# A change to a kernel

A Trainium2 kernel in Tile. Each change is traced through the code before it is run; then its result is given, and at the end why.

## The inputs

From the reference program:

~~~python
D_MODEL = 1024
BATCH = 1
SEQ = 256
DEPTH = 1
HEAD_DIM = 64
SB_HEADS = 8
SB_WIDTH = SB_HEADS * HEAD_DIM
RWKV_HEADS = 8
RWKV_WIDTH = RWKV_HEADS * HEAD_DIM
DECAY_RANK = 64
ICLR_RANK = 64
GATE_RANK = 128
RWKV_COLS = 3 * RWKV_WIDTH + DECAY_RANK + ICLR_RANK + GATE_RANK
IN_COLS = 3 * SB_WIDTH + RWKV_COLS + 2 * D_MODEL
PLE_DIM = 256
N_EXPERTS = 32
TOP_K = 4
EXPERT_HIDDEN = D_MODEL
SWIGLU_LIMIT = 7.0
SWIGLU_ALPHA = 1.702
Q_BLOCK = 128
MOE_BLOCK = 256
RMS_EPS = 1e-5
GN_EPS = 64e-5
kernel_name = "hybrid_stickbreak_rwkv7_moe_block"
_drawn_inputs = setup_inputs
def setup_inputs(seed: int = 0) -> dict:
    key = jax.random.key(seed)
    ks = jax.random.split(key, 32)
    L, D, E, F = DEPTH, D_MODEL, N_EXPERTS, EXPERT_HIDDEN
    nrm = lambda k, shape, s: jax.random.normal(k, shape, jnp.float32) * s
    return {
        "x": nrm(ks[0], (BATCH, SEQ, D), 1.0),
        "p": nrm(ks[1], (L, BATCH, SEQ, PLE_DIM), 1.0),
        "mix_norm_g": 1.0 + nrm(ks[2], (L, D), 0.02),
        "w_in": nrm(ks[3], (L, D, IN_COLS), D ** -0.5),
        "rwkv_mu": jax.random.uniform(ks[4], (L, RWKV_COLS), jnp.float32),
        "rwkv_w0": jax.random.uniform(ks[5], (L, RWKV_WIDTH), jnp.float32, -4.0, 1.0),
        "rwkv_w_up": nrm(ks[6], (L, DECAY_RANK, RWKV_WIDTH), 0.5 * DECAY_RANK ** -0.5),
        "rwkv_a0": nrm(ks[7], (L, RWKV_WIDTH), 0.1),
        "rwkv_a_up": nrm(ks[8], (L, ICLR_RANK, RWKV_WIDTH), ICLR_RANK ** -0.5),
        "rwkv_g_up": nrm(ks[9], (L, GATE_RANK, RWKV_WIDTH), GATE_RANK ** -0.5),
        "rwkv_k_k": 0.85 + nrm(ks[10], (L, RWKV_WIDTH), 0.05),
        "rwkv_k_a": 1.0 + nrm(ks[11], (L, RWKV_WIDTH), 0.05),
        "rwkv_r_k": nrm(ks[12], (L, RWKV_HEADS, HEAD_DIM), 0.1),
        "rwkv_lnx_w": 1.0 + nrm(ks[13], (L, RWKV_WIDTH), 0.02),
        "rwkv_lnx_b": nrm(ks[14], (L, RWKV_WIDTH), 0.01),
        "w_out_a": nrm(ks[15], (L, SB_WIDTH, D), SB_WIDTH ** -0.5),
        "w_out_b": nrm(ks[16], (L, RWKV_WIDTH, D), RWKV_WIDTH ** -0.5),
        "w_out": nrm(ks[17], (L, D, D), D ** -0.5),
        "ffn_norm_g": 1.0 + nrm(ks[18], (L, D), 0.02),
        "router_w": nrm(ks[19], (L, D, E), D ** -0.5),
        "router_b": nrm(ks[20], (L, E), 0.01),
        "exp_w1": nrm(ks[21], (L, E, D, 2 * F), D ** -0.5),
        "exp_b1": nrm(ks[22], (L, E, 2 * F), 0.01),
        "exp_w2": nrm(ks[23], (L, E, F, D), F ** -0.5),
        "exp_b2": nrm(ks[24], (L, E, D), 0.01),
        "ple_norm_g": 1.0 + nrm(ks[25], (L, D), 0.02),
        "ple_gate_w": nrm(ks[26], (L, D, D), D ** -0.5),
        "ple_proj_w": nrm(ks[27], (L, PLE_DIM, D), PLE_DIM ** -0.5),
        "final_norm_g": 1.0 + nrm(ks[28], (D,), 0.02),
    }
def setup_inputs(seed=0):
    import zlib
    import numpy as np
    out = dict(_drawn_inputs(seed))
    spreads = {}
    factors = {'rwkv_lnx_w': 2.733,
     'rwkv_lnx_b': 8.764,
     'exp_b1': 8.0,
     'exp_b2': 8.0,
     'ple_norm_g': 47.72,
     'final_norm_g': 7.513}
    for name, (base, spread) in spreads.items():
        noise = np.random.default_rng([zlib.crc32(name.encode()), seed]).standard_normal(out[name].shape)
        drawn = base * np.exp(spread * noise) if base else spread * noise
        out[name] = __import__('jax').numpy.asarray(drawn.astype(out[name].dtype))
    for name, factor in factors.items():
        out[name] = (out[name] * factor).astype(out[name].dtype)
    return out
~~~

## The kernel

This version passes the check below. Parts that the changes do not touch are left out, as marked.

~~~python
import math
from contextlib import ExitStack
import concourse.bass as bass
import concourse.tile as tile
from concourse import mybir
from concourse.bass import ds
from concourse._compat import with_exitstack
F32 = mybir.dt.float32
F32R = mybir.dt.float32r
I32 = mybir.dt.int32
U32 = mybir.dt.uint32
AF = mybir.ActivationFunctionType
OP = mybir.AluOpType
AX = mybir.AxisListType
PSUM = bass.MemoryType.PSUM
P = 128
D = 1024
KT = 8
S = 256
TB = 2
NE = 32
TOPK = 4
CAP = 64
SBW = 512
GN_EPS = 64e-5
# ... lines 26 to 32 stand in the diff
    tc: tile.TileContext,
    x, p, mix_norm_g, w_in, rwkv_mu, rwkv_w0, rwkv_w_up, rwkv_a0, rwkv_a_up,
    rwkv_g_up, rwkv_k_k, rwkv_k_a, rwkv_r_k, rwkv_lnx_w, rwkv_lnx_b,
    w_out_a, w_out_b, w_out, ffn_norm_g, router_w, router_b,
    exp_w1, exp_b1, exp_w2, exp_b2, ple_norm_g, ple_gate_w, ple_proj_w,
    final_norm_g, out,
    dbg=None, stop=99,
):
    nc = tc.nc
    V, A, G, PE = nc.vector, nc.scalar, nc.gpsimd, nc.tensor
    if dbg is None:
        dbg = lambda name, ap_: None
# ... lines 45 to 48 left out
    cst = ctx.enter_context(tc.tile_pool(name="cst", bufs=1))
    stream = ctx.enter_context(tc.tile_pool(name="stream", bufs=2))
    small = ctx.enter_context(tc.tile_pool(name="small", bufs=2))
    def mm(o, l, r, start, stop):
        PE.matmul(o, l, r, start=start, stop=stop)
    pro = ExitStack()
    gpool = pro.enter_context(tc.tile_pool(name="gpool", bufs=1, side="right"))
    apB = pro.enter_context(tc.tile_pool(name="apB", bufs=1, side="right"))
    apool_cm = ExitStack()
    ap_ = apool_cm.enter_context(tc.tile_pool(name="apool", bufs=1))
    x_sb = ap_.tile([P, TB, D], F32, tag="AR", name="x_sb")
    xv = x.rearrange("(tb q) d -> q tb d", q=P)
    for tb in range(TB):
# ... lines 62 to 65 left out
    def put_rows(key, ap, n):
        COL[key] = row[0]
        (A if key == "mix" else G).dma_start(prow[row[0]:row[0] + n, :], ap.rearrange("(n q) -> n q", q=P))
# ... lines 69 to 72 left out
    put_rows("a0", rwkv_a0[0], 4)
    put_rows("kk", rwkv_k_k[0], 4)
    put_rows("ka", rwkv_k_a[0], 4)
    put_rows("rk", rwkv_r_k[0].rearrange("h n -> (h n)"), 4)
    put_rows("lw", rwkv_lnx_w[0], 4)
    put_rows("lb", rwkv_lnx_b[0], 4)
    put_rows("ple", ple_norm_g[0], 8)
    put_rows("ffn", ffn_norm_g[0], 8)
    NROW = row[0]
    assert NROW == 66
    def load_piece(src, shape, pool=None):
# ... lines 84 to 92 stand in the diff
                wl.rearrange("q (a b) -> q a b", b=shape[1]))
    w_in_v = w_in.rearrange("(kt q) c -> q kt c", q=P)
    d0 = ap_.tile([P, P], F32, tag="d0", name="d0")
    G.iota(d0, pattern=[[1, P]], base=0, channel_multiplier=-1,
           allow_small_or_imprecise_dtypes=True)
    ident = cst.tile([P, P], F32, name="ident")
    V.tensor_scalar(ident, d0, 0.0, None, op0=OP.is_equal)
    ones = cst.tile([P, P], F32, name="ones")
    V.memset(ones, 1.0)
    triu = cst.tile([P, P], F32, name="triu")
    V.tensor_scalar(triu, d0, 0.0, None, op0=OP.is_gt)
    iota64 = cst.tile([P, 2, CAP], F32, name="iota64")
    G.iota(iota64, pattern=[[0, 2], [1, CAP]], base=1, channel_multiplier=0,
           allow_small_or_imprecise_dtypes=True)
    iota32 = cst.tile([P, NE], F32, name="iota32")
    G.iota(iota32, pattern=[[1, NE]], base=0, channel_multiplier=0,
           allow_small_or_imprecise_dtypes=True)
    i2 = cst.tile([P, CAP], F32, name="i2")
    V.tensor_tensor(i2, ident[:, 0:64], ident[:, 64:128], op=OP.add)
# ... lines 112 to 114 left out
    V.tensor_copy(identr, ident)
    tri_ge = ap_.tile([P, P], F32, tag="tri_ge", name="tri_ge")
    V.tensor_scalar(tri_ge, d0, 0.0, None, op0=OP.is_le)
# ... lines 118 to 124 left out
    V.tensor_tensor(rowi, rowi, coli, op=OP.bitwise_xor)
# ... lines 126 to 128 left out
    V.tensor_scalar(blk, xg, 64.0, None, op0=OP.is_lt)
    ltm = ap_.tile([P, P], F32, tag="e6", name="ltm")
    V.tensor_scalar(ltm, d0, 0.0, None, op0=OP.is_lt)
    V.tensor_tensor(xg, xg, ltm, op=OP.mult)
# ... lines 133 to 135 left out
    for l in range(6):
        V.tensor_tensor(lvl[:, l, :], lvl[:, l, :], lvl[:, l + 1, :], op=OP.subtract)
    V.tensor_tensor(lvl, lvl, ident.unsqueeze(1).to_broadcast([P, 7, P]), op=OP.add)
# ... lines 139 to 142 left out
    V.tensor_scalar(hge, hsel, 0.0, None, op0=OP.is_ge)
    V.scalar_tensor_tensor(hsel, hsel, 64.0, hge, op0=OP.is_lt, op1=OP.mult)
    pps_cm = ExitStack()
    pps = pps_cm.enter_context(tc.tile_pool(name="pps", bufs=2, space=PSUM))
    def bank(tag, bufs):
        return pps.tile([P, 512], F32, tag=tag, name=tag, bufs=bufs)
    def rstd_of(ss, n, scale, eps, tag):
        ms = small.tile([P, n], F32, tag=tag + "m", name=tag + "m")
        V.tensor_scalar(ms, ss, scale, eps, op0=OP.mult, op1=OP.add)
        r = small.tile([P, n], F32, tag=tag + "r", name=tag + "r")
        G.tensor_tensor(r, ms, nhalf[:, 0:n], op=OP.pow)
        return r
    def norm_T(src, junk, gcols, hH, hL, tag):
        ss = small.tile([P, TB], F32, tag="nss", name="nss")
        for tb in range(TB):
            A.activation(junk[tb], src[:, tb, :], AF.Square, accum_out=ss[:, tb:tb + 1])
        rs = rstd_of(ss, TB, 1.0 / D, RMS_EPS, "n")
        for tb in range(TB):
            if tb == 0:
                V.tensor_scalar(junk[tb], src[:, tb, :], rs[:, tb:tb + 1], None, op0=OP.mult)
            else:
                A.activation(junk[tb], src[:, tb, :], AF.Copy, scale=rs[:, tb:tb + 1])
        for k2 in range(4):
            ps = bank(tag, 2)
            for i in range(2):
                for tb in range(TB):
                    kt = 2 * k2 + i
                    PE.transpose(ps[:, i * 256 + tb * 128:i * 256 + (tb + 1) * 128],
                                 junk[tb][:, kt * P:(kt + 1) * P], ident)
            for i in range(2):
                kt = 2 * k2 + i
                pv = ps[:, i * 256:(i + 1) * 256]
                A.activation(hH[:, kt, :], pv, AF.Copy, scale=gcols[:, kt:kt + 1])
                V.scalar_tensor_tensor(hL[:, kt, :], pv, gcols[:, kt:kt + 1], hH[:, kt, :].bitcast(F32),
                                       op0=OP.mult, op1=OP.subtract)
    pc = cst.tile([P, NROW], F32, name="pc")
    psp = bank("z", 2)
    PE.transpose(psp[:, 0:NROW], prow, ident[0:NROW, 0:NROW])
    V.tensor_copy(pc, psp[:, 0:NROW])
    def col(key, i=0, n=1):
        return pc[:, COL[key] + i:COL[key] + i + n]
    omu = ap_.tile([P, 14], F32, tag="omu", name="omu")
    V.tensor_scalar(omu, col("mu", 0, 14), -1.0, 1.0, op0=OP.mult, op1=OP.add)
    oka = ap_.tile([P, 4], F32, tag="oka", name="oka")
    V.tensor_scalar(oka, col("ka", 0, 4), -1.0, 1.0, op0=OP.mult, op1=OP.add)
    def z_T(w, ps):
        wh, wl = w
        for i in range(2):
            o = ps[:, i * 256:(i + 1) * 256]
            cs = slice(i * P, (i + 1) * P)
            for kt in range(KT):
                mm(o, wh[:, kt, cs], hTH[:, kt, :], kt == 0, False)
                mm(o, wh[:, kt, cs], hTL[:, kt, :], False, False)
                mm(o, wl[:, kt, cs], hTH[:, kt, :], False, kt == KT - 1)
                if kt % 4 == 3:
                    yield 0
    def z_tok(w, ps, lH, lL):
        wh, wl = w
        for tb in range(TB):
            o = ps[:, tb * 256:(tb + 1) * 256]
            ts_ = slice(tb * P, (tb + 1) * P)
            for kt in range(KT):
                mm(o, lH[:, kt, ts_], wh[:, kt, :], kt == 0, False)
                mm(o, lL[:, kt, ts_], wh[:, kt, :], False, False)
                mm(o, lH[:, kt, ts_], wl[:, kt, :], False, kt == KT - 1)
                if kt % 4 == 3:
                    yield 0
    def run(gen):
        for _ in gen:
            pass
    def e4(tag):
        return ap_.tile([P, 4, S], F32, tag=tag, name="t_" + tag)
    def flat(t):
        return t.rearrange("q a b -> q (a b)")
    def lerp(ps, dst, m):
        for i in range(2):
            mu = col("mu", m + i)
            pv = ps[:, i * 256:(i + 1) * 256]
            A.activation(dst[:, i, :], pv, AF.Copy, scale=omu[:, m + i:m + i + 1])
            V.scalar_tensor_tensor(dst[:, i, 1:S], pv[:, 0:S - 1], mu, dst[:, i, 1:S],
                                   op0=OP.mult, op1=OP.add)
# ... lines 224 to 230 left out
    def load_next():
        if pos[0] < len(plan):
# ... lines 233 to 240 left out
            st_q.append((load_piece(src, sh), sh))
    def split_next():
        if pos[1] < len(plan):
            pos[1] += 1
            st, sh = st_q.pop(0)
# ... lines 246 to 252 left out
    for _ in range(2):
# ... lines 254 to 266 left out
    ps = bank("z", 2)
# ... lines 268 to 274 left out
        ps = bank("z", 2)
# ... lines 276 to 278 left out
    sg = e4("e4")
    a_t = e4("e5")
    g_t = e4("e6")
    for which in range(3):
        for c in range(2):
            ps = bank("r", 2)
            for i in range(2):
                j = 2 * c + i
                o = ps[:, i * 256:(i + 1) * 256]
                cs = slice(j * P, (j + 1) * P)
# ... lines 289 to 315 left out
    V.tensor_tensor(sg, Lm, sg, op=OP.subtract)
# ... lines 317 to 319 left out
    A.activation(Dk, Lm, AF.Exp, scale=-CDEC)
    Di = e4("e10")
    A.activation(Di, Lm, AF.Exp, scale=CDEC)
    sv = small.tile([P, 4], F32, tag="sv", name="sv")
    A.activation(sv, svx, AF.Exp, scale=-CDEC)
    Dp = e4("e7")
    A.activation(Dp, sg, AF.Exp, scale=-CDEC)
    dbg("@kk", None)
    pss = bank("r", 2)
    for tb in range(TB):
# ... lines 330 to 338 left out
        for tb in range(TB):
# ... lines 340 to 348 left out
        ps = bank("z", 2)
# ... lines 350 to 369 left out
    V.tensor_tensor(kp, kp, k_t, op=OP.mult)
    AR = ap_.tile([P, 4, 2, S], F32, tag="AR", name="AR")
    V.scalar_tensor_tensor(AR[:, :, 0, :], kkn, -1.0, Dp, op0=OP.mult, op1=OP.mult)
    V.tensor_tensor(a_t, kkn, a_t, op=OP.mult)
    V.tensor_tensor(AR[:, :, 1, :], r_t, Dk, op=OP.mult)
    V.tensor_tensor(a_t, a_t, Di, op=OP.mult)
    Bt = a_t
    Kt = Di
    V.tensor_tensor(Kt, kp, Di, op=OP.mult)
# ... lines 379 to 387 left out
    def rwkv_chain():
        gram = {}
        MT, T, TT, X = {}, {}, {}, {}
        for tb in range(TB):
            dbg(f"@gram{tb}", None)
            MT[tb] = ap_.tile([P, 8, P], F32R, tag=("e7", "e14")[tb], name="MT")
            for h in range(8):
                j, pp = divmod(h, 2)
                rows = slice(pp * 64, pp * 64 + 64)
                cs = slice(tb * P, (tb + 1) * P)
# ... lines 398 to 410 left out
        for tb in range(TB):
# ... lines 412 to 440 left out
        for tb in range(TB):
# ... lines 442 to 484 left out
        for tb in range(TB):
# ... lines 486 to 552 left out
        pss = bank("t", 4)
        for tb in range(TB):
# ... lines 555 to 561 left out
        V.tensor_tensor(yc, yc, g_t, op=OP.mult)
# ... lines 563 to 580 left out
        ps = bank("z", 2)
# ... lines 582 to 588 left out
    def att_pair(j, qc, kc, vc):
# ... lines 590 to 592 left out
        t = ap_.tile([P, 2, 384], F32, tag="at", name="at", bufs=1)
        for pp in range(2):
            rows = slice(pp * 64, pp * 64 + 64)
# ... lines 596 to 600 left out
        A.activation(t, t, AF.Exp, scale=-1.0)
        A.activation(t, t, AF.Ln, bias=1.0)
        V.scalar_tensor_tensor(t, z, 0.0, t, op0=OP.max, op1=OP.add)
# ... lines 604 to 621 left out
        ps = bank("r", 2)
# ... lines 623 to 654 left out
    def outproj(key, yH, yL):
        for c in range(2):
            dbg("@oproj", None)
            wh, wl = next_w()
            for c2 in range(2):
                ps = bank("z", 2)
                for i in range(2):
                    o = ps[:, i * 256:(i + 1) * 256]
                    cs = slice((2 * c2 + i) * P, (2 * c2 + i + 1) * P)
                    for j in range(4):
                        mm(o, wh[:, j, cs], yH[:, j, :], j == 0, False)
                        mm(o, wh[:, j, cs], yL[:, j, :], False, False)
                        mm(o, wl[:, j, cs], yH[:, j, :], False, j == 3)
                    yield 0
                gt = gates[key, 2 * c + c2]
                V.tensor_tensor(flat(gt), flat(gt), ps, op=OP.mult)
    def fill_gen():
        box = []
        for n in qkv(0, box):
            yield n
# ... lines 675 to 677 left out
        for n in mix(chain(att_pair(0, *box), att_pair(1, *box)), rest):
            yield n
        for n in rest:
            yield n
        for n in qkv(1, qkv1):
            yield n
        rest = chain(gate_chunk(("b", 0)), gate_chunk(("b", 1)), gate_chunk(("b", 2)), gate_chunk(("b", 3)))
        for n in mix(chain(att_pair(2, *qkv1), att_pair(3, *qkv1)), rest):
            yield n
        for n in rest:
            yield n
        for n in outproj("a", yaH, yaL):
            yield n
    fill = fill_gen()
    for n in rwkv_chain():
        for _ in range(n):
            next(fill, None)
# ... lines 695 to 697 left out
    apool_cm.close()
    ex = ctx.enter_context(tc.tile_pool(name="ex", bufs=1, reuse_waits="tile"))
    acc = ex.tile([P, TB, D], F32, name="acc")
    for tb in range(TB):
        nc.sync.dma_start(acc[:, tb, :], xv[:, tb, :])
    gB = ex.tile([P, D], F32, tag="y", name="gB", bufs=3)
    nc.sync.dma_start(gB, ffn_norm_g[0:1, :].partition_broadcast(P))
    rb = ex.tile([P, NE], F32, name="rb")
    nc.sync.dma_start(rb, router_b[0:1, :].partition_broadcast(P))
    rw = ex.tile([P, KT, NE], F32, name="rw")
    nc.sync.dma_start(rw, router_w[0].rearrange("(kt q) e -> q kt e", q=P))
    V.tensor_tensor(rw, rw, col("ffn", 0, 8).unsqueeze(2).to_broadcast([P, KT, NE]), op=OP.mult)
    mH, mL = [], []
    for c in range(4):
        ga, gb = gates["a", c], gates["b", c]
        V.tensor_tensor(ga, ga, gb, op=OP.add)
        mH.append(gpool.tile([P, 2, S], F32R, tag=f"gm1_{2 * c}", name=f"mH{c}"))
        mL.append(gpool.tile([P, 2, S], F32R, tag=f"gm1_{2 * c + 1}", name=f"mL{c}"))
        A.activation(mH[c], ga, AF.Copy)
        V.tensor_tensor(mL[c], ga, mH[c].bitcast(F32), op=OP.subtract)
    dbg("@wout", None)
    xT = ex.tile([P, KT, S], F32, tag="gu", name="xT")
    xg = [ex.tile([P, D], F32, tag="y", name="xg", bufs=3) for _ in range(TB)]
    ss4 = small.tile([P, TB, 4], F32, tag="ss4", name="ss4")
    lgp = bank("r", 2)
    def after(c):
        pst = bank("t", 4)
        for i in range(2):
            for tb in range(TB):
                PE.transpose(pst[:, i * 256 + tb * P:i * 256 + (tb + 1) * P],
                             acc[:, tb, (2 * c + i) * P:(2 * c + i + 1) * P], ident)
        A.activation(flat(xT[:, 2 * c:2 * c + 2, :]), pst, AF.Copy)
    for c in range(4):
        ps = bank("z", 2)
        cs = slice(c * 256, (c + 1) * 256)
        wh, wl = next_w()
        for tb in range(TB):
            o = ps[:, tb * 256:(tb + 1) * 256]
            ts_ = slice(tb * P, (tb + 1) * P)
            for kt in range(KT):
                lH, lL = mH[kt // 2][:, kt % 2, ts_], mL[kt // 2][:, kt % 2, ts_]
                mm(o, lH, wh[:, kt, :], kt == 0, False)
                mm(o, lL, wh[:, kt, :], False, False)
                mm(o, lH, wl[:, kt, :], False, kt == KT - 1)
        V.tensor_tensor(acc[:, :, cs], acc[:, :, cs], ps.rearrange("q (a b) -> q a b", b=256), op=OP.add)
        for tb in range(TB):
            sqj = ex.tile([P, 256], F32, tag="sqj", name="sqj")
            A.activation(sqj, acc[:, tb, cs], AF.Square, accum_out=ss4[:, tb, c:c + 1])
            G.tensor_tensor(xg[tb][:, cs], acc[:, tb, cs], gB[:, cs], op=OP.mult)
# ... lines 747 to 749 left out
    dbg("x1", acc)
    dbg("@route", None)
    ss = small.tile([P, TB], F32, tag="nss", name="ss2")
    V.tensor_reduce(ss, ss4, axis=AX.X, op=OP.add)
    rs = rstd_of(ss, TB, 1.0 / D, RMS_EPS, "n")
    for tb in range(TB):
        for kt in range(KT):
            mm(lgp[:, tb * NE:(tb + 1) * NE], xT[:, kt, tb * P:(tb + 1) * P], rw[:, kt, :], kt == 0, kt == KT - 1)
    lg = ex.tile([P, TB, NE], F32, name="lg")
    mx = ex.tile([P, TB, 8], F32, name="mx")
    ix = ex.tile([P, TB, 8], U32, name="ix")
    for tb in range(TB):
        V.scalar_tensor_tensor(lg[:, tb, :], lgp[:, tb * NE:(tb + 1) * NE], rs[:, tb:tb + 1], rb,
                               op0=OP.mult, op1=OP.add)
# ... lines 764 to 767 left out
    V.tensor_tensor(gt, mx[:, :, 0:TOPK], mx[:, :, 0:1].to_broadcast([P, TB, TOPK]), op=OP.subtract)
# ... lines 769 to 771 left out
    oh = ex.tile([P, TB * TOPK, NE], F32, name="oh")
    V.tensor_tensor(oh, iota32.unsqueeze(1).to_broadcast([P, TB * TOPK, NE]),
                    ixf.rearrange("q b k -> q (b k)").unsqueeze(2).to_broadcast([P, TB * TOPK, NE]),
                    op=OP.is_equal)
    mask = ex.tile([P, TB, NE], F32, name="mask")
    V.tensor_reduce(mask, oh.rearrange("q (b k) e -> q b e k", k=TOPK), axis=AX.X, op=OP.add)
    rkp = bank("r", 2)
    mm(rkp[:, 0:NE], triu, mask[:, 0, :], True, True)
    mm(rkp[:, NE:2 * NE], triu, mask[:, 1, :], True, False)
    mm(rkp[:, NE:2 * NE], ones, mask[:, 0, :], False, True)
    mm(rkp[:, 2 * NE:3 * NE], ones, mask[:, 0, :], True, False)
    mm(rkp[:, 2 * NE:3 * NE], ones, mask[:, 1, :], False, True)
    slot = ex.tile([P, TB, NE], F32, name="slot")
    V.scalar_tensor_tensor(slot, rkp[:, 0:2 * NE].rearrange("q (b e) -> q b e", e=NE), 1.0, mask,
                           op0=OP.add, op1=OP.mult)
    gsum = small.tile([P, TB], F32, tag="gsum", name="gsum")
    V.tensor_reduce(gsum, gt, axis=AX.X, op=OP.add)
    V.reciprocal(gsum, gsum)
    V.tensor_tensor(gt, gt, gsum.unsqueeze(2).to_broadcast([P, TB, TOPK]), op=OP.mult)
    V.tensor_tensor(oh, oh, gt.rearrange("q b k -> q (b k)").unsqueeze(2).to_broadcast([P, TB * TOPK, NE]),
                    op=OP.mult)
    Wg = ex.tile([P, TB, NE], F32, name="Wg")
    V.tensor_reduce(Wg, oh.rearrange("q (b k) e -> q b e k", k=TOPK), axis=AX.X, op=OP.add)
    dbg("Wg", Wg)
    cnt = small.tile([P, 1], F32, tag="cnt", name="cnt")
    V.tensor_reduce(cnt, rkp[:, 2 * NE:3 * NE], axis=AX.X, op=OP.max)
    cnti = small.tile([P, 1], I32, tag="cnti", name="cnti")
    V.tensor_copy(cnti, cnt)
    over = nc.values_load(cnti[0:1, 0:1], min_val=0, max_val=S)
    wov_g = ex.tile([P, TB, NE], F32, name="wov_g")
    V.scalar_tensor_tensor(wov_g, slot, float(CAP), Wg, op0=OP.is_gt, op1=OP.mult)
    hfH = ex.tile([P, TB, D], F32R, tag="hfH", name="hfH")
    hfL = ex.tile([P, TB, D], F32R, tag="hfL", name="hfL")
    for tb in range(TB):
        A.activation(hfH[:, tb, :], xg[tb], AF.Copy, scale=rs[:, tb:tb + 1])
        V.scalar_tensor_tensor(hfL[:, tb, :], xg[tb], rs[:, tb:tb + 1], hfH[:, tb, :].bitcast(F32),
                               op0=OP.mult, op1=OP.subtract)
    dbg("hf", hfH)
    pps_cm.close()
    pro.close()
    if stop <= 2:
        return
    dbg("@setup", None)
    st2 = ctx.enter_context(tc.tile_pool(name="st2", bufs=1, side="right", reuse_waits="tile"))
# ... lines 816 to 843 stand in the diff
            ptr[0] += 1
            k, e, n, hh = seq[i]
            src = {"w1": w1v[e], "w2": w2v[e], "pg": gwv}[k][:, hh * 4:hh * 4 + 4, n * 512:(n + 1) * 512]
            if i % NST < 2:
                ldq.append(load_piece(src, (4, 512)))
            else:
                st = st2.tile([P, 2048], F32, tag="st2", name="st2", bufs=NST - 2)
                nc.sync.dma_start(st.rearrange("q (a b) -> q a b", b=512), src)
                ldq.append(st)
    def issue_splits(upto):
# ... lines 854 to 906 stand in the diff
            gt_t[e] = (xbank("gT"), xbank("uT"))
        for i in range(2):
            for f in (2 * n, 2 * n + 1):
                mm(gt_t[e][i][:, f * 64:(f + 1) * 64], gu_t[e][:, i, f * P:(f + 1) * P], i2, True, True)
    def swiglu(e):
# ... lines 912 to 951 stand in the diff
    ps = xbank("m", 2)
    for tb in range(TB):
        PE.transpose(ps[0:NE, tb * P:(tb + 1) * P], Wg[:, tb, :], ident)
    V.tensor_copy(wgT, ps[0:NE, 0:S])
    for tb in range(TB):
        for n in range(2):
            cs = slice(n * 512, (n + 1) * 512)
            ps = xbank("sc")
            mm(ps, wgT[:, tb * P:(tb + 1) * P], b2s[:, cs], True, True)
# ... lines 961 to 976 stand in the diff
                cs = slice(n * 512, (n + 1) * 512)
                bb = ex.tile([P, 512], F32, tag="us", name="bb")
# ... lines 979 to 990 stand in the diff
                    V.tensor_tensor(gu, pss[tb], bb, op=OP.add)
                    g2 = gu.rearrange("q (f two) -> q two f", two=2)
                    gs = ex.tile([P, 512], F32, tag="gs", name="ogs")
                    V.tensor_scalar(gs[:, 0:256], g2[:, 0, :], 7.0, None, op0=OP.min)
                    A.activation(gs[:, 256:512], gs[:, 0:256], AF.Sigmoid, scale=1.702)
                    V.tensor_tensor(gs[:, 0:256], gs[:, 0:256], gs[:, 256:512], op=OP.mult)
                    V.tensor_scalar(gs[:, 256:512], g2[:, 1, :], 7.0, -7.0, op0=OP.min, op1=OP.max)
                    V.scalar_tensor_tensor(gs[:, 0:256], gs[:, 256:512], 1.0, gs[:, 0:256],
                                           op0=OP.add, op1=OP.mult)
                    ps = xbank("m", 2)
                    for f in range(2):
                        PE.transpose(ps[:, f * P:(f + 1) * P], gs[:, f * P:(f + 1) * P], ident)
                    V.tensor_copy(hT[n // 2][:, 2 * (n % 2):2 * (n % 2) + 2, tb * P:(tb + 1) * P],
                                  ps[:, 0:256].rearrange("q (a b) -> q a b", b=P))
            for n in range(2):
# ... lines 1006 to 1012 stand in the diff
                        for k in range(2):
                            mm(pss[tb], hT[qq // 2][:, 2 * (qq % 2) + k, tb * P:(tb + 1) * P], st[:, k, :],
                               qq == 0 and k == 0, qq == 3 and k == 1)
# ... lines 1016 to 1046 stand in the diff
    nc.sync.dma_start(psb_, p.rearrange("(tb q) c -> q tb c", q=P))
    pw = ex.tile([P, 2, D], F32, tag="hfL", name="pw")
    nc.sync.dma_start(pw, ple_proj_w[0].rearrange("(kt q) d -> q kt d", q=P))
    pT = ex.tile([P, 2, S], F32, tag="sg", name="pT")
    ps = xbank("m", 2)
    for kt in range(2):
        for tb in range(TB):
            PE.transpose(ps[:, kt * 256 + tb * P:kt * 256 + (tb + 1) * P],
                         psb_[:, tb, kt * P:(kt + 1) * P], ident)
    V.tensor_copy(flat(pT), ps)
    pp_ = ex.tile([P, TB, D], F32, tag="hfH", name="pp_")
    for tb in range(TB):
        for n in range(2):
            ps = xbank("m", 2)
            for kt in range(2):
                mm(ps, pT[:, kt, tb * P:(tb + 1) * P], pw[:, kt, n * 512:(n + 1) * 512], kt == 0, kt == 1)
            A.activation(pp_[:, tb, n * 512:(n + 1) * 512], ps, AF.Copy)
    fB = ex.tile([P, D], F32, tag="y", name="fB", bufs=3)
    nc.sync.dma_start(fB, final_norm_g.unsqueeze(0).partition_broadcast(P))
    dbg("@plen", None)
    hn = [ex.tile([P, D], F32, tag="y", name="hn", bufs=3) for _ in range(TB)]
    hpH = [ex.tile([P, 4, S], F32R, tag="xp", name="hpH", bufs=2) for _ in range(2)]
    hpL = [ex.tile([P, 4, S], F32R, tag="hp", name="hpL", bufs=2) for _ in range(2)]
    ss = small.tile([P, TB], F32, tag="nss", name="ss3")
    for tb in range(TB):
        A.activation(hn[tb], acc[:, tb, :], AF.Square, accum_out=ss[:, tb:tb + 1])
    rs = rstd_of(ss, TB, 1.0 / D, RMS_EPS, "n")
    V.tensor_scalar(hn[0], acc[:, 0, :], rs[:, 0:1], None, op0=OP.mult)
    A.activation(hn[1], acc[:, 1, :], AF.Copy, scale=rs[:, 1:2])
    gcols = col("ple", 0, 8)
    for k2 in range(4):
        ps = xbank("gu", 2)
        for i in range(2):
            for tb in range(TB):
                kt = 2 * k2 + i
                PE.transpose(ps[:, i * 256 + tb * P:i * 256 + (tb + 1) * P],
                             hn[tb][:, kt * P:(kt + 1) * P], ident)
        for i in range(2):
            kt = 2 * k2 + i
            pv = ps[:, i * 256:(i + 1) * 256]
            A.activation(hpH[kt // 4][:, kt % 4, :], pv, AF.Copy, scale=gcols[:, kt:kt + 1])
            V.scalar_tensor_tensor(hpL[kt // 4][:, kt % 4, :], pv, gcols[:, kt:kt + 1],
                                   hpH[kt // 4][:, kt % 4, :].bitcast(F32), op0=OP.mult, op1=OP.subtract)
    dbg("@pleg", None)
    ss4 = small.tile([P, TB, 2], F32, tag="ss4", name="ss5")
    for n in range(2):
# ... lines 1093 to 1099 stand in the diff
                    mm(pss[tb], hpH[hh][:, k, ts_], wh[:, k, :], hh == 0 and k == 0, False)
                    mm(pss[tb], hpL[hh][:, k, ts_], wh[:, k, :], False, False)
                    mm(pss[tb], hpH[hh][:, k, ts_], wl[:, k, :], False, hh == 1 and k == 3)
        for tb in range(TB):
            sg_ = ex.tile([P, 512], F32, tag=("gs", "sg")[tb], name="psg")
            A.activation(sg_, pss[tb], AF.Sigmoid)
            V.tensor_tensor(sg_, sg_, pp_[:, tb, cs], op=OP.mult)
            V.tensor_tensor(acc[:, tb, cs], acc[:, tb, cs], sg_, op=OP.add)
            us = ex.tile([P, 512], F32, tag="us", name="psq")
            A.activation(us, acc[:, tb, cs], AF.Square, accum_out=ss4[:, tb, n:n + 1])
    dbg("@fin", None)
    ss = small.tile([P, TB], F32, tag="nss", name="ss6")
    V.tensor_reduce(ss, ss4, axis=AX.X, op=OP.add)
    rs = rstd_of(ss, TB, 1.0 / D, RMS_EPS, "n")
    ov = out.rearrange("(tb q) d -> q tb d", q=P)
    for tb in range(TB):
        for n in range(2):
            cs = slice(n * 512, (n + 1) * 512)
            V.scalar_tensor_tensor(acc[:, tb, cs], acc[:, tb, cs], rs[:, tb:tb + 1], fB[:, cs],
                                   op0=OP.mult, op1=OP.mult)
            (nc.sync if n == 0 else A).dma_start(ov[:, tb, cs], acc[:, tb, cs])
_INS = ["x", "p", "mix_norm_g", "w_in", "rwkv_mu", "rwkv_w0", "rwkv_w_up", "rwkv_a0", "rwkv_a_up",
        "rwkv_g_up", "rwkv_k_k", "rwkv_k_a", "rwkv_r_k", "rwkv_lnx_w", "rwkv_lnx_b",
        "w_out_a", "w_out_b", "w_out", "ffn_norm_g", "router_w", "router_b",
        "exp_w1", "exp_b1", "exp_w2", "exp_b2", "ple_norm_g", "ple_gate_w", "ple_proj_w",
        "final_norm_g"]
_OUTS = [((1, 256, 1024), "float32")]
def kernel(**inputs):
# ... lines 1128 to 1134 left out
    for name in _INS:
        a = _np.ascontiguousarray(inputs[name])
        arrays[f"in_{name}_dram"] = a
        args.append(nc.dram_tensor(f"in_{name}_dram", a.shape, _mybir.dt.from_np(a.dtype),
                                   kind="ExternalInput").ap())
    for i, (shape, dtype) in enumerate(_OUTS):
        dt = _mybir.dt.from_np(_np.dtype(dtype))
        args.append(nc.dram_tensor(f"out_{i}_dram", shape, dt, kind="ExternalOutput").ap())
# ... lines 1143 to 1146 left out
~~~

## The check

Each version is built for the chip and then run in the instruction-level simulator with its race detector on. The run must end, and the outputs must be finite and agree with the reference within bounds. A version can fail by a data race, a semaphore race, a deadlock, NaN or inf, wrong values, a read of memory that it has not written, or a refusal by the build. The simulator fills memory that was never written with NaN and refuses most reads of bytes that still belong to an earlier tile. Tile gives a tile its slot at its first write; tiles of one tag take their slots in the order in which the code first writes them, while other ready work may be reordered; a deadlock over slots is found when the kernel is built.

## Change 1, to the kernel above

~~~diff
--- before.py
+++ after.py
@@ -26,7 +26,8 @@
 RMS_EPS = 1e-5
 CDEC = math.exp(-0.5)
 NREF = 1
-OVF_AT = 3
+OVF_AT = 4
+SWL = 3
 @with_exitstack
 def tile_decoder_block(
     ctx: ExitStack,
@@ -84,9 +85,9 @@
         st = (pool or stream).tile([P, 2048], F32, tag="st", name="st", bufs=2)
         nc.sync.dma_start(st.rearrange("q (a b) -> q a b", b=shape[1]), src)
         return st
-    def split_piece(st, shape):
-        wh = stream.tile([P, 2048], F32R, tag="wh", name="wh", bufs=2)
-        wl = stream.tile([P, 2048], F32R, tag="wl", name="wl", bufs=2)
+    def split_piece(st, shape, pool=None):
+        wh = (pool or stream).tile([P, 2048], F32R, tag="wh", name="wh", bufs=1 if pool else 2)
+        wl = (pool or stream).tile([P, 2048], F32R, tag="wl", name="wl", bufs=1 if pool else 2)
         A.activation(wh, st, AF.Copy)
         V.tensor_tensor(wl, st, wh.bitcast(F32), op=OP.subtract)
         return (wh.rearrange("q (a b) -> q a b", b=shape[1]),
@@ -816,28 +817,29 @@
     xps = ctx.enter_context(tc.tile_pool(name="xps", bufs=1, space=PSUM, reuse_waits="tile"))
     def xbank(tag, bufs=1):
         return xps.tile([P, 512], F32, tag=tag, name=tag, bufs=bufs)
-    b1f = ex.tile([64, 2 * D], F32, tag="gu", name="b1f")
-    for i in range(2):
-        nc.sync.dma_start(b1f[32 * i:32 * i + 32, :], exp_b1[0])
-    b1s = ex.tile([64, 2 * D], F32R, name="b1s")
+    b1f = ex.tile([P, D], F32, tag="gu", name="b1f")
+    for i in range(4):
+        nc.sync.dma_start(b1f[32 * i:32 * i + 32, :], exp_b1[0][:, (i // 2) * D:(i // 2 + 1) * D])
+    b1s = ex.tile([P, D], F32R, name="b1s")
     A.activation(b1s, b1f, AF.Copy)
-    V.tensor_tensor(b1s[32:64, :], b1f[32:64, :], b1s[32:64, :].bitcast(F32), op=OP.subtract)
-    ohb = ex.tile([64, NE], F32R, name="ohb")
-    V.tensor_scalar(ohb, i2[0:64, 0:NE], 0.5, None, op0=OP.mult)
-    V.tensor_scalar(ohb[32:64, :], i2[32:64, 32:64], 0.5, None, op0=OP.mult)
+    for i in (32, 96):
+        V.tensor_tensor(b1s[i:i + 32, :], b1f[i:i + 32, :], b1s[i:i + 32, :].bitcast(F32), op=OP.subtract)
+    ohb = ex.tile([P, NE], F32R, name="ohb")
+    for i in range(4):
+        V.tensor_scalar(ohb[32 * i:32 * i + 32, :], i2[32 * i:32 * i + 32, 32 * (i % 2):32 * (i % 2) + 32], 0.5,
+                        None, op0=OP.mult)
     w1v = exp_w1[0].rearrange("e (kt q) f -> e q kt f", q=P)
     w2v = exp_w2[0].rearrange("e (kt q) f -> e q kt f", q=P)
     gwv = ple_gate_w[0].rearrange("(kt q) c -> q kt c", q=P)
     seq = []
     for e in range(NE + 1):
-        for n in range(4):
-            if e < NE:
-                seq += [("w1", e, n, 0), ("w1", e, n, 1)]
-            if e > 0 and n < 2:
-                seq += [("w2", e - 1, n, 0), ("w2", e - 1, n, 1)]
+        w1p = [("w1", e, n, hh) for n in range(4) for hh in range(2)] if e < NE else []
+        w2p = [("w2", e - 1, n, hh) for n in range(2) for hh in range(2)] if e > 0 else []
+        seq += w1p[:6] + w2p[:2] + w1p[6:] + w2p[2:] if e < NE - 1 else w1p + w2p
     seq += [("pg", 0, n, h) for n in range(2) for h in range(2)]
     ldq, spq, ptr = [], {}, [0, 0]
     NST = 8
+    NW = 3
     def issue_loads(upto):
         while ptr[0] < min(upto, len(seq)):
             i = ptr[0]
@@ -854,53 +856,59 @@
         while ptr[1] < min(upto, len(seq)):
             i = ptr[1]
             ptr[1] += 1
-            spq[seq[i]] = split_piece(ldq.pop(0), (4, 512))
+            spq[seq[i]] = split_piece(ldq.pop(0), (4, 512), st2 if i % 3 == 2 else None)
             issue_loads(i + 1 + NST)
-    def piece(key):
-        i = seq.index(key)
-        issue_splits(i + 2)
-        return spq.pop(key)
     issue_loads(NST)
-    xp_t, pt_t, gu_t, gt_t, hp_t, y_t = {}, {}, {}, {}, {}, {}
-    def prep(e):
+    p_t, xp_t, xs_t, pp_t, pt_t, gu_t, gt_t, hp_t, y_t, ps_t = ({} for _ in range(10))
+    i64 = iota64.rearrange("q a b -> q (a b)")
+    def onehots(e):
         dbg("@prep", None)
         p1 = ex.tile([P, TB, CAP], F32R, tag="p1", name="p1", bufs=2)
         p2 = ex.tile([P, TB, P], F32, tag="p2", name="p2", bufs=2)
-        i64 = iota64.rearrange("q a b -> q (a b)")
         for tb in range(TB):
             G.tensor_scalar(p1[:, tb, :], iota64[:, 0, :], slot[:, tb, e:e + 1], None, op0=OP.is_equal)
+        for tb in range(TB):
             G.tensor_scalar(p2[:, tb, :], i64, slot[:, tb, e:e + 1], Wg[:, tb, e:e + 1],
                             op0=OP.is_equal, op1=OP.mult)
-        xp = ex.tile([P, KT, P], F32R, tag="xp", name="xp", bufs=2)
-        for k2 in range(2):
-            ps = xbank("m", 2)
-            for k in range(4):
-                kt = 4 * k2 + k
-                for i, hf in enumerate((hfH, hfL)):
-                    for tb in range(TB):
-                        mm(ps[:, k * P + i * 64:k * P + i * 64 + 64], hf[:, tb, kt * P:(kt + 1) * P],
-                           p1[:, tb, :], tb == 0, tb == 1)
-            A.activation(flat(xp[:, 4 * k2:4 * k2 + 4, :]), ps, AF.Copy)
-        xp_t[e] = xp
-        ps = xbank("m", 2)
-        for tb in range(TB):
-            PE.transpose(ps[:, tb * P:(tb + 1) * P], p2[:, tb, :], ident)
-        pt = ex.tile([P, S], F32, tag="pt", name="pt", bufs=3)
-        A.activation(pt, ps[:, 0:S], AF.Copy)
-        pt_t[e] = pt
-    def m1(e, n):
+        p_t[e] = (p1, p2)
+    def gather(e, kt):
+        dbg("@prep", None)
+        if kt == 0:
+            xp_t[e] = ex.tile([P, KT, P], F32R, tag="xp", name="xp", bufs=2)
+        if kt % 4 == 0:
+            xs_t[e] = xbank("m", 2)
+        ps = xs_t[e]
+        for i, hf in enumerate((hfH, hfL)):
+            for tb in range(TB):
+                mm(ps[:, (kt % 4) * P + i * 64:(kt % 4) * P + i * 64 + 64], hf[:, tb, kt * P:(kt + 1) * P],
+                   p_t[e][0][:, tb, :], tb == 0, tb == 1)
+    def gather_out(e, k2):
+        A.activation(flat(xp_t[e][:, 4 * k2:4 * k2 + 4, :]), xs_t[e], AF.Copy)
+    def scat_T(e):
+        dbg("@prep", None)
+        ps = pp_t[e] = xbank("m", 2)
+        for tb in range(TB):
+            PE.transpose(ps[:, tb * P:(tb + 1) * P], p_t[e][1][:, tb, :], ident)
+    def scat_out(e):
+        pt_t[e] = ex.tile([P, S], F32, tag="pt", name="pt", bufs=4)
+        A.activation(pt_t[e], pp_t[e][:, 0:S], AF.Copy)
+    def m1(e, n, hh, wh, wl):
         dbg("@m1", None)
+        if hh == 0:
+            ps = ps_t["gu", e, n] = xbank("gu", 2)
+            rows = slice(64 * (n // 2), 64 * (n // 2) + 64)
+            mm(ps, ohb[rows, e:e + 1].to_broadcast([64, P]), b1s[rows, (n % 2) * 512:(n % 2 + 1) * 512],
+               True, False)
+        ps = ps_t["gu", e, n]
+        for k in range(4):
+            kt = 4 * hh + k
+            mm(ps, xp_t[e][:, kt, :], wh[:, k, :], False, False)
+            mm(ps, xp_t[e][:, kt, :], wl[:, k, :], False, kt == 7)
+    def m1_out(e, n):
         if n == 0:
             gu_t[e] = ex.tile([P, 2, D], F32, tag="gu", name="gu")
-        ps = xbank("gu", 2)
-        mm(ps, ohb[:, e:e + 1].to_broadcast([64, P]), b1s[:, n * 512:(n + 1) * 512], True, False)
-        for hh in range(2):
-            wh, wl = piece(("w1", e, n, hh))
-            for k in range(4):
-                kt = 4 * hh + k
-                mm(ps, xp_t[e][:, kt, :], wh[:, k, :], False, False)
-                mm(ps, xp_t[e][:, kt, :], wl[:, k, :], False, kt == 7)
-        A.activation(gu_t[e][:, :, n * 256:(n + 1) * 256], ps.rearrange("q (f two) -> q two f", two=2), AF.Copy)
+        A.activation(gu_t[e][:, :, n * 256:(n + 1) * 256],
+                     ps_t.pop(("gu", e, n)).rearrange("q (f two) -> q two f", two=2), AF.Copy)
     def tr(e, n):
         dbg("@tr", None)
         if n == 0:
@@ -912,40 +920,55 @@
         dbg("@sw", None)
         gp, up = gt_t.pop(e)
         gs = ex.tile([P, 512], F32, tag="gs", name="gs")
+        us = ex.tile([P, 512], F32, tag="us", name="us")
+        sg_ = ex.tile([P, 512], F32, tag="sg", name="sg_")
         V.tensor_scalar(gs, gp, 7.0, None, op0=OP.min)
-        sg_ = ex.tile([P, 512], F32, tag="sg", name="sg_")
+        V.tensor_scalar(us, up, 7.0, -7.0, op0=OP.min, op1=OP.max)
+        yield
         A.activation(sg_, gs, AF.Sigmoid, scale=1.702)
-        us = ex.tile([P, 512], F32, tag="us", name="us")
-        V.tensor_scalar(us, up, 7.0, -7.0, op0=OP.min, op1=OP.max)
         G.tensor_tensor(gs, gs, sg_, op=OP.mult)
+        yield
         V.scalar_tensor_tensor(us, us, 1.0, gs, op0=OP.add, op1=OP.mult)
-        hp = ex.tile([P, KT, P], F32R, tag="hp", name="hp", bufs=2)
+        yield
+        hp = hp_t[e] = ex.tile([P, KT, P], F32R, tag="hp", name="hp", bufs=2)
         u3 = us.rearrange("q (a b) -> q a b", b=64)
         A.activation(hp[:, :, 0:64], u3, AF.Copy)
+        yield
         V.tensor_tensor(hp[:, :, 64:P], u3, hp[:, :, 0:64].bitcast(F32), op=OP.subtract)
-        hp_t[e] = hp
-    def m2(e, n):
+    def m2(e, n, hh, wh, wl):
         dbg("@m2", None)
+        if hh == 0:
+            ps_t["y"] = xbank("y", 1)
+        for k in range(4):
+            kt = 4 * hh + k
+            mm(ps_t["y"], hp_t[e][:, kt, :], wh[:, k, :], kt == 0, False)
+            mm(ps_t["y"], hp_t[e][:, kt, :], wl[:, k, :], False, kt == 7)
+    def m2_out(e, n):
         if n == 0:
             y_t[e] = ex.tile([P, D], F32, tag="y", name="y", bufs=3)
-        ps = xbank("y", 1)
-        for hh in range(2):
-            wh, wl = piece(("w2", e, n, hh))
-            for k in range(4):
-                kt = 4 * hh + k
-                mm(ps, hp_t[e][:, kt, :], wh[:, k, :], kt == 0, False)
-                mm(ps, hp_t[e][:, kt, :], wl[:, k, :], False, kt == 7)
-        A.activation(y_t[e][:, n * 512:(n + 1) * 512], ps, AF.Copy)
-    def scatter(e):
+        A.activation(y_t[e][:, n * 512:(n + 1) * 512], ps_t["y"], AF.Copy)
+    def scatter(e, u):
         dbg("@sc", None)
-        for tb in range(TB):
-            for n in range(2):
-                ps = xbank("sc")
-                cs = slice(n * 512, (n + 1) * 512)
-                for i, ee in enumerate((e - 1, e)):
-                    mm(ps, pt_t[ee][:, tb * P:(tb + 1) * P], y_t[ee][:, cs], i == 0, i == 1)
-                V.tensor_tensor(acc[:, tb, cs], acc[:, tb, cs], ps, op=OP.add)
-    prep(0)
+        n, tb = divmod(u, 2)
+        ps = ps_t["sc"] = xbank("sc")
+        cs = slice(n * 512, (n + 1) * 512)
+        for i, ee in enumerate((e - 1, e)):
+            mm(ps, pt_t[ee][:, tb * P:(tb + 1) * P], y_t[ee][:, cs], i == 0, i == 1)
+    def scatter_out(e, u):
+        n, tb = divmod(u, 2)
+        cs = slice(n * 512, (n + 1) * 512)
+        V.tensor_tensor(acc[:, tb, cs], acc[:, tb, cs], ps_t["sc"], op=OP.add)
+    def nexts(g):
+        return lambda: next(g, None)
+    ms = ExitStack()
+    ms.enter_context(tc.manual_schedule())
+    onehots(0)
+    for kt in range(8):
+        gather(0, kt)
+        if kt % 4 == 3:
+            gather_out(0, kt // 4)
+    scat_T(0)
+    scat_out(0)
     b2s = ex.tile([NE, D], F32, tag="y", name="b2s", bufs=3)
     nc.sync.dma_start(b2s, exp_b2[0])
     wgT = ex.tile([NE, S], F32, name="wgT")
@@ -961,16 +984,16 @@
             V.tensor_tensor(acc[:, tb, cs], acc[:, tb, cs], ps, op=OP.add)
     def overflow():
         dbg("@ovf", None)
-        hf = [ex.tile([P, D], F32, tag="y", name="hf", bufs=3) for _ in range(TB)]
-        hfT = ex.tile([P, KT, S], F32, tag="gu", name="hfT")
-        for tb in range(TB):
-            V.tensor_tensor(hf[tb], hfH[:, tb, :].bitcast(F32), hfL[:, tb, :].bitcast(F32), op=OP.add)
+        hfT = [ex.tile([P, 4, S], F32, tag="hp", name="hfT", bufs=2) for _ in range(2)]
+        for tb in range(TB):
+            hf = ex.tile([P, D], F32, tag="gu", name="hf")
+            V.tensor_tensor(hf, hfH[:, tb, :].bitcast(F32), hfL[:, tb, :].bitcast(F32), op=OP.add)
             for kt in range(KT):
-                ps = xbank("m", 2)
-                PE.transpose(ps[:, 0:P], hf[tb][:, kt * P:(kt + 1) * P], ident)
-                V.tensor_copy(hfT[:, kt, tb * P:(tb + 1) * P], ps[:, 0:P])
+                ps = xbank("gu", 2)
+                PE.transpose(ps[:, 0:P], hf[:, kt * P:(kt + 1) * P], ident)
+                V.tensor_copy(hfT[kt // 4][:, kt % 4, tb * P:(tb + 1) * P], ps[:, 0:P])
         with tc.For_i(0, NE, 1) as ei:
-            hT = [ex.tile([P, 4, S], F32, tag=t, name="hT", bufs=2) for t in ("hp", "xp")]
+            hT = [ex.tile([P, 4, S], F32, tag=t, name="hT", bufs=n) for t, n in (("y", 3), ("xp", 2))]
             wcol = small.tile([P, TB], F32, tag="wcol", name="wcol", bufs=1)
             V.tensor_copy(wcol, wov_g[:, :, ds(ei, 1)].rearrange("q b o -> q (b o)"))
             for n in range(4):
@@ -979,12 +1002,12 @@
                 nc.sync.dma_start(bb, exp_b1[0, ds(ei, 1), cs].partition_broadcast(P))
                 pss = [xbank("gu", 2) for _ in range(TB)]
                 for qq in range(4):
-                    st = ex.tile([P, 2, 512], F32, tag="y", name="ow", bufs=3)
+                    st = ex.tile([P, 2, 512], F32, tag="gu", name="ow")
                     nc.sync.dma_start(st, exp_w1[0, ds(ei, 1), qq * 256:(qq + 1) * 256, cs].rearrange(
                         "o (kt q) f -> q (o kt) f", q=P))
                     for tb in range(TB):
                         for k in range(2):
-                            mm(pss[tb], hfT[:, 2 * qq + k, tb * P:(tb + 1) * P], st[:, k, :],
+                            mm(pss[tb], hfT[qq // 2][:, 2 * (qq % 2) + k, tb * P:(tb + 1) * P], st[:, k, :],
                                qq == 0 and k == 0, qq == 3 and k == 1)
                 for tb in range(TB):
                     gu = ex.tile([P, 512], F32, tag="sg", name="ogu")
@@ -1006,7 +1029,7 @@
                 cs = slice(n * 512, (n + 1) * 512)
                 pss = [xbank("gu", 2) for _ in range(TB)]
                 for qq in range(4):
-                    st = ex.tile([P, 2, 512], F32, tag="y", name="ow2", bufs=3)
+                    st = ex.tile([P, 2, 512], F32, tag="gu", name="ow2")
                     nc.sync.dma_start(st, exp_w2[0, ds(ei, 1), qq * 256:(qq + 1) * 256, cs].rearrange(
                         "o (kt q) f -> q (o kt) f", q=P))
                     for tb in range(TB):
@@ -1016,31 +1039,56 @@
                 for tb in range(TB):
                     V.scalar_tensor_tensor(acc[:, tb, cs], pss[tb], wcol[:, tb:tb + 1], acc[:, tb, cs],
                                            op0=OP.mult, op1=OP.add)
-    for e in range(NE + 1):
-        if e == OVF_AT:
+    first = {}
+    for i, (k, e, n, hh) in enumerate(seq):
+        first.setdefault((k, e), i)
+        first[k, e, n, hh] = i
+    pre, post = {}, {}
+    def due(d, i, fn, *a):
+        d.setdefault(i, []).append((fn, a))
+    NP = first["pg", 0]
+    for e in range(NE):
+        b = first["w1", e]
+        if e + 1 < NE:
+            due(pre, b, onehots, e + 1)
+            for kt in range(8):
+                due(post, b + kt, gather, e + 1, kt)
+            due(pre, b + 4, gather_out, e + 1, 0)
+            due(pre, b + 8, gather_out, e + 1, 1)
+            c = b + 7 if e == 0 else b + 9
+            due(post, c, scat_T, e + 1)
+            due(pre, c + 1, scat_out, e + 1)
+        for n in range(4):
+            c = first["w1", e, n, 1]
+            due(pre, c + 1, m1_out, e, n)
+            due(post, c + 1, tr, e, n)
+        g = swiglu(e)
+        c = first["w1", e, 3, 1]
+        for i in range(5):
+            due(post, c + (1 + i // 2 if e + 1 == NE else 1 + i if e == 0 else SWL + i), nexts(g))
+        for n in range(2):
+            due(pre, first["w2", e, n, 1] + 1, m2_out, e, n)
+        if e % 2 == 1:
+            c = first["w2", e, 1, 1] + 1
+            for u in range(4):
+                i = c + 2 * u if e < NE - 1 else c + u
+                due(post, i, scatter, e, u)
+                due(pre, i + 1, scatter_out, e, u)
+    issue_splits(NW - 1)
+    for i in range(NP + 6):
+        if i == first.get(("w1", OVF_AT)):
             with tc.If(over > CAP):
                 overflow()
-        if e < NE:
-            m1(e, 0)
-        if e > 0:
-            m2(e - 1, 0)
-        if e < NE:
-            m1(e, 1)
-            tr(e, 0)
-        if e > 0:
-            m2(e - 1, 1)
-        if e < NE:
-            m1(e, 2)
-            tr(e, 1)
-        if e > 0 and e % 2 == 0:
-            scatter(e - 1)
-        if e < NE:
-            m1(e, 3)
-            tr(e, 2)
-            if e + 1 < NE:
-                prep(e + 1)
-            tr(e, 3)
-            swiglu(e)
+        for fn, a in pre.pop(i, []):
+            fn(*a)
+        if i < NP:
+            issue_splits(i + NW)
+            k, e, n, hh = seq[i]
+            (m1 if k == "w1" else m2)(e, n, hh, *spq.pop(seq[i]))
+        for fn, a in post.pop(i, []):
+            fn(*a)
+    assert not pre and not post
+    ms.close()
     dbg("x2", acc)
     dbg("@ple", None)
     psb_ = ex.tile([P, TB, 256], F32, tag="gs", name="psb_")
@@ -1093,7 +1141,8 @@
         pss = [xbank(t) for t in ("gT", "uT")]
         cs = slice(n * 512, (n + 1) * 512)
         for hh in range(2):
-            wh, wl = piece(("pg", 0, n, hh))
+            issue_splits(NP + 2 * n + hh + NW)
+            wh, wl = spq.pop(("pg", 0, n, hh))
             for tb in range(TB):
                 ts_ = slice(tb * P, (tb + 1) * P)
                 for k in range(4):
~~~

### Trace

Step 1. Hunks in order.
- Constants: `OVF_AT = 4`, `SWL = 3`.
- `split_piece` may put `wh`/`wl` in a passed pool with bufs=1.
- `b1f`/`b1s` become [P, D] and `ohb` becomes [P, NE], in four 32-row blocks.
- `seq` is reordered. `NW = 3`, and `piece` goes away.
- `prep` splits into onehots/gather/scat. m1, m2 and scatter split into issue and `_out` parts, swiglu becomes a generator stepped by `next`, and `pt` gets bufs=4.
- `tc.manual_schedule()` wraps the expert phase.
- Overflow: `hfT` moves to tag hp, `hf` and the weights to gu, one `hT` to y.
- The main loop becomes `pre`/`post` tables. PLE uses `issue_splits` and `spq.pop`.

Step 2. Are the bias rows right? Block i holds columns `(i // 2) * D` onward: rows 0-63 hold the first half twice, rows 64-127 the second half twice. Blocks 32 and 96 become `b1f - b1s`, the low parts, with both inputs in one quadrant. `i2` has a one at column r%64 of row r. Row 96+k therefore has it at 32+k, inside `32 * (i % 2)` onward for i=3; row 64+k has it at k, which i=2 takes. So `ohb` is 0.5 at [32i+k, k] everywhere. For n=2, rows 64-127 and columns 0:512 give bias D..D+511; n=3 gives the rest. The 0.5 is doubled later by `i2` folding the two 64-row halves. Operands `ohb[rows]` and `b1s[rows]` both start at 0 or 64 with K=64, a legal row position. The values match the old ones.

Step 3. Weight slots. At i, `issue_splits(i + NW)` splits through i+2 before piece i is consumed. Trip i=0: pieces 0 and 1 in stream, 2 in st2. Trip 1: piece 3 takes piece 0's slot, already consumed. Trip 2: piece 4 takes piece 1's. Trip 3: piece 5 takes st2 after piece 2. Any three consecutive indices hold one with i%3==2, so three live pairs always fit. Load i+8 follows split i in the same residue class: two stream slots and six st2 slots. At i=NP-1 the splits reach pg index 1; PLE then asks for NP+3 and onward, clipped by `len(seq)`. Keys are popped in order.

Step 4. Block layout. Block 0 has 8 pieces (0-7). Blocks 1..30 have 12: w1 at b..b+5, w2(e-1,0) at b+6,7, w1 n=3 at b+8,9, w2(e-1,1) at b+10,11. Block 31 has w1 at b..b+7 and w2(30) at b+8..11. Block 32 has w2(31), then pg at NP.

Step 5. Gather, by hand. In block e, `gather(e + 1, kt)` runs post b+kt and its outs pre b+4 and b+8. The kt=4 bank is taken post b+4, after the first out, so overwriting `xs_t` loses nothing. For e=0, `scat_T(1)` comes post 7 after gather kt=7: two m banks live, two exist. The outs run pre 8, before `m1(1,0,0)` at 8. For e≥1, scat at b+9 and out at b+10. Each start=True in the bank follows a finished group on other columns; under the Trainium skill's PSUM page it clears bits, not data.

Step 6. Could a tile be first written before an older one's last reader, which an in-order program might not resolve?
- xp: xp[e+1] is written at b+4; xp[e-1] was last read in block e-1.
- gu tile: `m1_out(e + 1, 0)` pre b'+2; `tr(e, 3)` ran at b+10.
- gT/uT: `tr(e + 1, 0)` post b'+2; the swiglu step reading them is post b'.
- hp: written at b'+3, read by w2 from b'+6, or b31+8 in the last w1 block.
- y bank: `m2_out` runs pre, before the next m2 at that index, also at b31+10 and b32.
- y tiles: scatter(e) runs at +0,+2,+4,+6 of block e+2, and y[e+1] is first written pre +8.
- pt: pt[e+3] is first written at +10 of block e+2. Until +6, pt[e-1..e+2] are live: exactly four, and bufs=4.
- sc: each `scatter_out` precedes the next scatter.
- p1/p2: p[e-1] was last read in block e-2.
None cycles.

Step 7. Swiglu. The first `next` pops `gt_t`. For e=0 the steps are post 8..12, with `tr(0, 3)` registered first at 8; w2(0) begins at 14. For e=31 the steps are at c+1, c+1, c+2, c+2, c+3, up to b31+10, before b32. The fifth `next` runs the subtract and ends on the default. `tr` for n=3 is registered ahead at c+1.

Step 8. Overflow at i=b4, before `pre`. Live: xp[4], y[2] (half written; its second half is still in the y bank), gT/uT of expert 3, pt, and the weight pairs. hp[2] was read last at b3+11, and hp[3] is not yet written, so `hfT` gets both slots. `hT` takes one of two free y slots and the one free xp slot. gu is free since tr(3,3), and `hf` then `ow` use it in turn. gs/us/sg of expert 2 are finished. The printed overflow lines use banks m and gu, both empty then. Afterwards xp[5] needs the slot `hT` releases; slots come from a free pool, so xp[4] does not block it. hT indexing is unchanged, and `hfT[qq // 2][:, 2 * (qq % 2) + k` names kt=2qq+k as before.

Step 9. End of the tables. scatter(31,u) is post NP+u, with the last out at pre NP+4, inside `range(NP + 6)`. scatter(29) is at b31..b31+6. Every due index is reached, so the assertion holds. All sixteen odd pairs are added, and bias b2 once.

Step 10. Space, since st2 gains 16 KiB. Right side: 6×8+16 = 64 KiB. Stream: 48. In `ex`, in bytes: acc 8192, y 12288, gu 8192, hfH+hfL 16384, xp 8192, hp 8192, b1s 4096, pt 4096, gs/us/sg 6144, p1 1024, p2 2048, rw 1024, sqj 1024, oh 1024, wgT 1024; rb, lg, mx, ix, mask, slot, Wg, wov_g, ohb and gate scraps about 1800. That is about 84,700, or 82.8 KiB. cst, printed part, is about 2.7 KiB, and small, printed part, is under 1. The total is near 199 KiB plus a few left-out constants, against about 208. Some room remains, though the left-out constants are not seen.

Step 11. PSUM: m 2, gu 2, gT, uT, y, sc make eight banks. No bank is read while an unfinished group is written: each out follows the stop of its group. Does splitting y and its bank across the If lose an order? The tiles are ordinary tracked ones, whose reader `m2_out(2, 1)` comes after. `manual_schedule` with an If and a loop inside is a builder matter the printed lines do not decide.

Step 12. Weighing. No fault follows from the printed lines. The riskiest new access is `scatter` reading `pt` tiles, four of them live, while later ones are made; `bufs=4` with the scatter ending at +6 and the write at +10 closes it. Next is `hfT` on both hp slots, closed by swiglu(3) reaching its hp write only at b4+3. Residual doubt is space and the manual schedule. The forecast is a pass.

Verdict before the run: it passes the check (chance of passing: 82 in 100).

### Result

The version passed the check.

## Why change 1 passed

A near version deadlocked:

~~~text
DeadlockException: Deadlock detected!
Tile pw_12180 (needed by I-12181, InstDMACopy from kernel.py::1097) is waiting for a slot of tag 'hfL' of pool 'ex' (bufs=1); all of that tag's slots are held by hfL_3105.
Tile hf_4228 (needed by I-4225, BassTileConditionalBlock from kernel.py::1080) is waiting for a slot of tag 'y' of pool 'ex' (bufs=3); only 1 of that tag's slots is held (by y_4153), but this control-flow block can't start until as many are free as its body uses.
If the tiles on a line above must be live at the same time, raise bufs= for their tag or give some of them another tag.
  line 1192, in kernel: with _tile.TileContext(nc) as tc:
~~~

From that version to this one:

~~~diff
--- before.py
+++ after.py
@@ -987,5 +987,5 @@
         hfT = [ex.tile([P, 4, S], F32, tag="hp", name="hfT", bufs=2) for _ in range(2)]
         for tb in range(TB):
-            hf = ex.tile([P, D], F32, tag="y", name="hf", bufs=3)
+            hf = ex.tile([P, D], F32, tag="gu", name="hf")
             V.tensor_tensor(hf, hfH[:, tb, :].bitcast(F32), hfL[:, tb, :].bitcast(F32), op=OP.add)
             for kt in range(KT):
@@ -1066,5 +1066,5 @@
         c = first["w1", e, 3, 1]
         for i in range(5):
-            due(post, c + (SWL + i if e + 1 < NE else 1 + i // 2), nexts(g))
+            due(post, c + (1 + i // 2 if e + 1 == NE else 1 + i if e == 0 else SWL + i), nexts(g))
         for n in range(2):
             due(pre, first["w2", e, n, 1] + 1, m2_out, e, n)
~~~

The most fragile place is `with tc.If(over > CAP)` at the first w1 piece of expert 4. It runs before that index's `pre` entries, so `m2_out(2, 1)` is still to come and expert 2's `y` tile must stay live. The message gives the deciding rule for tag y here: this block cannot start until as many of that tag's slots are free as its body uses. With `bufs=3` and one held, two are free.

The near body wrote two `hf` tiles and one `hT` under tag y. Since two free slots were not enough, the body must have counted as three, and the third slot was held by `y_4153`, most likely expert 2's `y` tile, which only code behind the block could release. The stalled `pw` is most likely downstream of that.

With `hf` under `tag="gu"`, the body needs one y slot, for `hT`. The one gu slot is free: `tr(3, 3)` ran at b3+10, and `m1_out(4, 0)` comes at b4+2. Both hp slots are free as well: hp[2] was last read at b3+11, and hp[3] is written at b4+3.

The other differing line moves swiglu(0) to indices 8..12. The near formula gives 10..14, so the low half of hp would be issued after the first w2(0) matmuls at 14. That fault was not run, because the build stopped first.

On a chip. No chip run of this version is shown, and a pass in the simulator leaves that open.

The trace in hindsight. The forecast was right. Step 8 decided it: "`hT` takes one of two free y slots", with gu free after tr(3,3). It counted free slots correctly without stating that the block claims them all at once. Step 7 placed swiglu(0) at 8..12, ahead of w2(0) at 14, which is the other differing line. Step 10's space total and step 11's `manual_schedule` around an If rested on left-out lines or unprinted builder behaviour; the pass settles both for this build. Step 12 ranked the `pt` tiles as riskiest, while the near version broke on y.

To carry over. When a conditional block sits inside a hand-ordered software pipeline, count for each tag the tiles its body uses, up to the tag's `bufs`, less those of them that already hold their slots, against the slots free at that exact index, including tiles whose last access is issued just after the block. Also check the first trip's shorter block separately, since offsets that suit the middle trips can put a write behind its reader.
